# A change to a kernel

A Trainium2 kernel in Tile. Each change is traced through the code before it is run; then its result is given, and at the end why.

## The inputs

From the reference program:

~~~python
D_MODEL = 1024
BATCH = 1
SEQ = 1024
DEPTH = 1
DSW_GROUPS = ((128, 1), (512, 4), (2048, 16))
N_DSW_GROUPS = 3
DSW_HEADS_PER_GROUP = 4
DSW_HEAD_DIM = 64
DSW_BLOCK = 128
DSW_QKV_WIDTH = N_DSW_GROUPS * DSW_HEADS_PER_GROUP * DSW_HEAD_DIM
DSW_OUT_WIDTH = DSW_HEADS_PER_GROUP * DSW_HEAD_DIM
ROPE_THETA = 10000.0
GDN_HEADS = 8
GDN_HEAD_DIM = 128
GDN_WIDTH = GDN_HEADS * GDN_HEAD_DIM
GDN_CONV = 4
GDN_CHUNK = 64
D_FF = 2816
EPS = 1e-6
IN_WIDTHS = (DSW_QKV_WIDTH, DSW_QKV_WIDTH, DSW_QKV_WIDTH,
             3 * GDN_WIDTH,
             GDN_HEADS, GDN_HEADS,
             GDN_WIDTH,
             D_MODEL, D_MODEL)
D_IN = sum(IN_WIDTHS)
kernel_name = "hybrid_dilated_swa_gated_deltanet_macaron"
_drawn_inputs = setup_inputs
def setup_inputs(seed: int = 0) -> dict:
    key = jax.random.key(seed)
    ks = jax.random.split(key, 20)
    f32 = jnp.float32
    def nrm(k, shape, fan_in):
        return jax.random.normal(k, shape, f32) * (fan_in ** -0.5)
    def gain(k, shape):
        return 1.0 + 0.01 * jax.random.normal(k, shape, f32)
    dt = jnp.exp(jax.random.uniform(ks[9], (DEPTH, GDN_HEADS), f32, np.log(1e-3), np.log(1e-1)))
    return {
        "x": jax.random.normal(ks[0], (BATCH, SEQ, D_MODEL), f32),
        "ffn1_norm": gain(ks[1], (DEPTH, D_MODEL)),
        "ffn1_w_gate": nrm(ks[2], (DEPTH, D_MODEL, D_FF), D_MODEL),
        "ffn1_w_up": nrm(ks[3], (DEPTH, D_MODEL, D_FF), D_MODEL),
        "ffn1_w_down": nrm(ks[4], (DEPTH, D_FF, D_MODEL), D_FF),
        "mix_norm": gain(ks[5], (DEPTH, D_MODEL)),
        "w_in": nrm(ks[6], (DEPTH, D_MODEL, D_IN), D_MODEL),
        "gdn_conv_w": nrm(ks[7], (DEPTH, GDN_CONV, 3 * GDN_WIDTH), GDN_CONV),
        "gdn_a_log": jnp.log(jax.random.uniform(ks[8], (DEPTH, GDN_HEADS), f32, 1.0, 16.0)),
        "gdn_dt_bias": dt + jnp.log(-jnp.expm1(-dt)),
        "gdn_out_norm": gain(ks[10], (DEPTH, GDN_HEAD_DIM)),
        "w_branch_a": nrm(ks[11], (DEPTH, DSW_OUT_WIDTH, D_MODEL), DSW_OUT_WIDTH),
        "w_branch_b": nrm(ks[12], (DEPTH, GDN_WIDTH, D_MODEL), GDN_WIDTH),
        "w_out": nrm(ks[13], (DEPTH, D_MODEL, D_MODEL), D_MODEL),
        "ffn2_norm": gain(ks[14], (DEPTH, D_MODEL)),
        "ffn2_w_gate": nrm(ks[15], (DEPTH, D_MODEL, D_FF), D_MODEL),
        "ffn2_w_up": nrm(ks[16], (DEPTH, D_MODEL, D_FF), D_MODEL),
        "ffn2_w_down": nrm(ks[17], (DEPTH, D_FF, D_MODEL), D_FF),
        "final_norm": gain(ks[18], (D_MODEL,)),
    }
def setup_inputs(seed=0):
    import zlib
    import numpy as np
    out = dict(_drawn_inputs(seed))
    spreads = {}
    factors = {'ffn1_norm': 8.0,
     'mix_norm': 8.0,
     'gdn_out_norm': 8.0,
     'ffn2_norm': 8.0,
     'final_norm': 5.804}
    for name, (base, spread) in spreads.items():
        noise = np.random.default_rng([zlib.crc32(name.encode()), seed]).standard_normal(out[name].shape)
        drawn = base * np.exp(spread * noise) if base else spread * noise
        out[name] = __import__('jax').numpy.asarray(drawn.astype(out[name].dtype))
    for name, factor in factors.items():
        out[name] = (out[name] * factor).astype(out[name].dtype)
    return out
~~~

## The kernel

This version passes the check below. Parts that the changes do not touch are left out, as marked.

~~~python
from contextlib import ExitStack, contextmanager
import numpy as np
import concourse.bass as bass
import concourse.tile as tile
from concourse import mybir
F32 = mybir.dt.float32
F32R = mybir.dt.float32r
I32 = mybir.dt.int32
AF = mybir.ActivationFunctionType
ALU = mybir.AluOpType
AX = mybir.AxisListType
P = 128
T = 1024
D = 1024
DFF = 2816
KT = D // P
NT = T // P
EPS = 1e-6
NEG = -1.0e30
# ... lines 20 to 22 left out
C_LOG, C_GG, C_GA, C_GB = 5376, 5392, 6416, 7440
HEADS = 8
# ... lines 25 to 28 left out
def const_arrays():
# ... lines 30 to 38 left out
    band = (j[None, :] >= i[:, None]) & (j[None, :] <= i[:, None] + P)
    band = np.where(band, 0.0, NEG).astype(np.float32)
    pair = (i[:, None] % 2 == i[None, :] % 2) & (i[None, :] <= i[:, None])
    pair = np.where(pair, 0.0, NEG).astype(np.float32)
    incl = (i[:, None] <= i[None, :]).astype(np.float32)
    strict = (i[:, None] > i[None, :]).astype(np.float32)
    ident = np.eye(P, dtype=np.float32)
# ... lines 46 to 48 left out
    masks = np.concatenate([ident, incl, strict, unit.reshape(P, 256), band, pair], 1)
# ... lines 50 to 52 left out
BANKS = {"mm": 2, "tA": 2, "tM": 2, "tC": 2}
def psum(C, tag):
    return C.pp.tile([P, 512], F32, name=tag, tag=tag, bufs=BANKS[tag])
@contextmanager
def band(C, name):
    saved = C.tc.cur_priority
    C.tc.cur_priority = C.bands[name]
    yield
    C.bands[name] = C.tc.cur_priority
    C.tc.cur_priority = saved
TILES = {"ka": 9, "xp": 2, "U": 2, "Tm": 1, "vb": 1, "g": 1}
def t4(C, tag, dt=F32):
    return C.mx.tile([P, T + (32 if tag == "Tm" else 4)], dt, name=tag, tag=tag, bufs=TILES[tag])
def t4c(C, tag, dt=F32):
    return t4(C, tag, dt)[:, :T].rearrange("p (c t) -> p c t", t=P)
def rsqrt_cols(C, ssq, scale, eps, n, tag):
# ... lines 69 to 72 left out
    nc.vector.tensor_scalar(v, ssq, scale, eps, op0=ALU.mult, op1=ALU.add)
    yi = y.bitcast(I32)
    nc.vector.tensor_scalar(yi, v.bitcast(I32), 1, -1, op0=ALU.logical_shift_right, op1=ALU.bitwise_xor)
    nc.vector.tensor_tensor(out=yi, in0=yi, in1=C.magic[:, :n], op=ALU.add)
    for _ in range(3):
        nc.vector.tensor_tensor(out=t, in0=y, in1=y, op=ALU.mult)
        nc.vector.scalar_tensor_tensor(t, t, -0.5, v, op0=ALU.mult, op1=ALU.mult)
        nc.vector.scalar_tensor_tensor(y, t, 1.5, y, op0=ALU.add, op1=ALU.mult)
    return y, v
def load_w(C, parts, width):
# ... lines 83 to 88 left out
    nc.scalar.copy(H[:, :width], raw[:, :width])
    (nc.gpsimd if C.pool_split else nc.vector).tensor_tensor(out=L[:, :width], in0=raw[:, :width], in1=H[:, :width].bitcast(F32), op=ALU.subtract)
# ... lines 91 to 97 left out
def proj(C, wH, wL, a, tag, kt=KT, xH=None, xL=None, col=None, ps=None, n0=0, n=512):
    nc = C.nc
    xH = C.hH if xH is None else xH
    xL = C.hL if xL is None else xL
    col = a * 512 if col is None else col
    ps = psum(C, tag) if ps is None else ps
# ... lines 104 to 111 left out
    C.nc.vector.tensor_tensor(out=Ld, in0=src, in1=Hd.bitcast(F32), op=ALU.subtract)
def load_gain(C, g):
    gB = C.tp.tile([P, D], F32, name="gB", tag="gB", bufs=1)
    C.nc.sync.dma_start(gB, bass.AP(tensor=g.tensor, offset=g.offset, ap=[[0, P], [1, D]]))
    return gB
def rstd(C, x_t, pool):
    sq = pool.tile([P, D], F32, name="sq", tag="sq", bufs=1)
    ssq = C.tp.tile([P, 1], F32, name="ssq", tag="ssq", bufs=4)
    C.nc.scalar.activation(sq, x_t, AF.Square, accum_out=ssq)
    return rsqrt_cols(C, ssq, 1.0 / D, EPS, 1, "rn")[0]
def make_h(C, x_t, t, gB, pool, bufs, on_dve=False):
# ... lines 123 to 127 left out
    else:
        nc.gpsimd.tensor_tensor(out=xs, in0=x_t, in1=gB, op=ALU.mult)
        r = rstd(C, x_t, pool)
        nc.scalar.activation(xs, xs, AF.Copy, scale=r)
    def turn():
        for q in range(2):
            ps = psum(C, "tA")
            for f in range(4):
                nc.tensor.transpose(ps[:, f * P:f * P + P], xs[:, (q * 4 + f) * P:(q * 4 + f) * P + P], C.ident)
# ... lines 137 to 139 left out
def ff_split(C, src, n=512):
# ... lines 141 to 146 left out
    nc.scalar.copy(h, src)
# ... lines 148 to 157 left out
def ff_store(C, hid, f, a):
# ... lines 159 to 161 left out
    nc.scalar.copy(H, hid)
# ... lines 163 to 166 left out
    return C.ep.tile([P, 512], F32, name="e", tag="e", bufs=13)
def ff_plain(C, W, a, n=512, f0=0):
    nc = C.nc
    acc = [(psum(C, "mm"), psum(C, "tC")) for _ in W]
    for n0 in range(0, 512, n):
        for wpair, pair in zip(W, acc):
# ... lines 173 to 183 left out
def ff_blocks(C):
# ... lines 185 to 190 left out
    for k in range(4):
        r = []
        for kk, ts in ((k, lo), (k, hi), (4 + k, lo), (4 + k, hi)):
            v = ff_e(C)
            nc.vector.tensor_tensor(out=v, in0=hH[:, kk, ts].bitcast(F32), in1=hL[:, kk, ts].bitcast(F32), op=ALU.add)
            r.append(v)
# ... lines 197 to 204 left out
        keep.append(r21)
# ... lines 206 to 211 left out
QUAD_BANKS = ("mm", "tC", "tM")
def ff_pair(C, wg, wu, f0, B):
# ... lines 214 to 216 left out
    for w in (wg, wu):
        raw = ff_raw(C, cols(w, f0 * P, 256), 256)
        A.append([raw[:, q * 4:q * 4 + 4, m * P:m * P + P] for m in (0, 1) for q in (0, 1)])
    left = [{}, {}]
    s3 = [None, None]
    def prepare(n, i):
# ... lines 223 to 225 left out
        elif n == 6:
            s3[i] = C.ep.tile([P, 4, P], F32, name="s3", tag="s3", bufs=3)
            tt(out=s3[i], in0=a11, in1=a21, op=ALU.subtract)
            tt(out=a21, in0=a21, in1=a22, op=ALU.add)
# ... lines 230 to 242 left out
    for n, _, _ in STEPS:
# ... lines 244 to 248 left out
    for n, b, opens in STEPS:
        for i in (0, 1):
            if opens:
                banks[i][b] = psum(C, QUAD_BANKS[b])
# ... lines 253 to 260 left out
            if n == 1:
                p1[i] = ff_e(C)
                nc.scalar.copy(p1[i], ps)
            elif n == 6:
                u2[i] = ff_e(C)
                tt(out=u2[i], in0=ps, in1=p1[i], op=ALU.add)
            elif n == 7:
                u3[i] = ff_e(C)
                tt(out=u3[i], in0=ps, in1=p1[i], op=ALU.add)
                tt(out=u3[i], in0=banks[i][2], in1=u3[i], op=ALU.add)
# ... lines 271 to 282 left out
            elif n == 4:
                tt(out=p1[i], in0=ps, in1=p1[i], op=ALU.add)
# ... lines 285 to 289 left out
            elif n == 3:
                tt(out=u2[i], in0=ps, in1=u2[i], op=ALU.add)
# ... lines 292 to 296 left out
def ff_hidden(C, wg, wu, first=None):
    with C.tc.tile_pool(name="tb", bufs=1, reuse_waits="tile") as C.tb, C.tc.tile_pool(name="ep", bufs=1, reuse_waits="tile") as C.ep:
        if first is None:
# ... lines 300 to 310 left out
def ff_down(C, x_dram, wd, chunks, done):
    nc = C.nc
    acc = C.fp.tile([P, NT, D], F32, name="acc")
    f0 = 0
    def hid_tiles(p, n):
        out = []
        for nm, src in (("H", C.hdH), ("L", C.hdL)):
            v = C.fp.tile([P, 4, 256], F32R, name="hid" + nm, tag="hid" + nm, bufs=4)
            for k in range(n):
                nc.sync.dma_start(v[:, k].bitcast(F32), src[f0 + k][:, p * 256:p * 256 + 256])
            out.append(v)
# ... lines 322 to 325 left out
    def one(ci, t, nh, W, hid):
        n = len(W)
        ps = psum(C, "tC" if t % 2 else "mm")
        m = slice(t % 2 * P, t % 2 * P + P)
        seq = [(hid[x], k, w) for k in range(n) for x, w in ((0, 0), (0, 1), (1, 0))]
        for i, (hx, k, w) in enumerate(seq):
            nc.tensor.matmul(ps, hx[:, k, m], W[k][w], start=i == 0, stop=i == len(seq) - 1)
# ... lines 333 to 335 left out
        else:
            nc.vector.scalar_tensor_tensor(a, ps, 0.5, a, op0=ALU.mult, op1=ALU.add)
    for ci, n in enumerate(chunks):
        if ci < len(chunks) - 1:
            hid = None
            for nh in (0, 1):
                W = wtiles(nh, n)
                if hid is None:
                    hid = [hid_tiles(p, n) for p in range(4)]
                for t in range(NT):
                    one(ci, t, nh, W, hid[t // 2])
        else:
            Ws = [wtiles(0, n), wtiles(1, n)]
            hid = [hid_tiles(p, n) for p in range(4)]
            for t in range(NT):
# ... lines 351 to 353 left out
        if ci == 1:
            for t in range(NT):
                xt = C.fp.tile([P, D], F32, name="xt", tag="xg", bufs=3)
                nc.sync.dma_start(xt, x_dram[t * P:t * P + P])
                nc.vector.tensor_tensor(out=acc[:, t], in0=acc[:, t], in1=xt, op=ALU.add)
        f0 += n
def consts(C, I):
    nc = C.nc
    C.ident = C.cp.tile([P, P], F32, name="ident")
    nc.sync.dma_start(C.ident, I["masks"][:, 0:P])
    C.magic = C.cp.tile([P, 16], I32, name="magic")
    nc.vector.memset(C.magic, 0x5f3759df + 1)
def seq_tokens(t, rows, b, prev=False):
    return t[rows, (b - 1 if prev else b) * P:(b + 1) * P]
def values(C, I, w_in, g):
    nc = C.nc
    n = 272 if g == 0 else 256
    W = []
    V = []
    with band(C, "bulk"):
        k0 = 0
        for nk in ((3, 3, 2) if g == 0 else (4, 4)):
            ks = slice(k0, k0 + nk)
            def part(a, b, nk=nk):
                return lambda r: r[:, :nk * n].rearrange("p (k n) -> p k n", n=n)[:, :, a:b]
            parts = [(part(0, 256), cols(w_in, C_VA + g * 256, 256)[:, ks, :])]
            if g == 0:
                parts.append((part(256, 272), cols(w_in, C_LOG, 16)[:, ks, :]))
            H, L = load_w(C, parts, nk * n)
            W += [(H[:, i * n:i * n + n], L[:, i * n:i * n + n]) for i in range(nk)]
            k0 += nk
        for b in range(NT):
            if g == 0 and b % 4 == 0:
                Vt = t4(C, "ka")[:, :T].rearrange("p (b n) -> p b n", n=256)
            ps = psum(C, "mm")
            for k in range(KT):
                for i, (h, w) in enumerate(((C.hH, 0), (C.hH, 1), (C.hL, 0))):
                    nc.tensor.matmul(ps[:, :n], h[:, k, b * P:b * P + P], W[k][w],
                                     start=k == 0 and i == 0, stop=k == KT - 1 and i == 2)
            if g == 0:
                nc.scalar.copy(Vt[:, b % 4, :], ps[:, :256])
# ... lines 395 to 401 stand in the diff
            V = [None] * NT
            for q in range(2):
                Vt = t4(C, "ka")[:, :T].rearrange("p (b n) -> p b n", n=256)
                if g == 1:
                    src = C.vd[0][q * 512:q * 512 + 512, :].rearrange("(i r) f -> i r f", r=4)
                else:
                    src = C.vd[1].rearrange("(i r) f -> i r f", r=8)[:, q * 4:q * 4 + 4, :]
                nc.sync.dma_start(Vt, src)
                for r in range(4):
                    V[2 * r + q if g == 1 else q * 4 + r] = Vt[:, r, :]
    return V
def decay_cols(C, I):
    nc = C.nc
    n = NT * HEADS
    def col(name, dt=F32):
        return C.mx.tile([P, NT, HEADS], dt, name=name)
    pool = t4(C, "g")
    used = [0]
    def tmp(name, n=NT * HEADS):
        used[0] += n
        v = pool[:, used[0] - n:used[0]]
        return v.rearrange("p (c h) -> p c h", h=HEADS) if name else v
    prm = tmp("prm", 2 * HEADS)
    for i, nm in enumerate(("gdn_dt_bias", "gdn_a_log")):
        src = I[nm]
        nc.sync.dma_start(prm[:, i, :], bass.AP(tensor=src.tensor, offset=src.offset, ap=[[0, P], [1, HEADS]]))
    C.beta = col("beta")
# ... lines 429 to 432 left out
    nc.scalar.activation(e, t, AF.Exp)
    nc.vector.tensor_scalar(w, e, 1.0, None, op0=ALU.add)
# ... lines 435 to 438 left out
    nc.vector.tensor_tensor(out=u, in0=C.logit[:, :, 8:16], in1=prm[:, 0:1, :].to_broadcast([P, NT, HEADS]), op=ALU.add)
# ... lines 440 to 442 left out
    nc.scalar.activation(e2, t2, AF.Exp)
    nc.vector.tensor_scalar(w2, e2, 1.0, None, op0=ALU.add)
    nc.vector.tensor_scalar(t2, w2, -1.0, None, op0=ALU.add)
# ... lines 446 to 449 left out
    nc.vector.tensor_tensor(out=t2, in0=t2, in1=w2, op=ALU.add)
    nc.vector.scalar_tensor_tensor(u, u, 0.0, t2, op0=ALU.max, op1=ALU.add)
    nc.scalar.activation(prm[:, 1, :], prm[:, 1, :], AF.Exp)
    nc.vector.scalar_tensor_tensor(g, u, -1.0, prm[:, 1:2, :].to_broadcast([P, NT, HEADS]), op0=ALU.mult, op1=ALU.mult)
    C.gH, C.gL = col("gH", F32R), col("gL", F32R)
# ... lines 455 to 459 left out
    ps = psum(C, "tA")
    for i, m in enumerate((C.incl, C.strict, ones)):
        nc.tensor.matmul(ps[:, i * n:i * n + n], m, g2, start=True, stop=True)
    ex = C.mx.tile([P, 3, NT, HEADS], F32, name="ex")
    nc.scalar.activation(ex.rearrange("p a c h -> p (a c h)"), ps[:, :3 * n], AF.Exp)
    C.eG, C.eS, C.eGl = ex[:, 0], ex[:, 1], ex[:, 2]
    C.neG = col("neG")
    nc.vector.tensor_scalar(C.neG, C.eG, -1.0, None, op0=ALU.mult)
def rope_tile(C, w_in, c0, g):
    nc = C.nc
    raw, sw, out = t4(C, "xp")[:, :T], t4(C, "vb")[:, :T], t4(C, "ka")[:, :T]
    with band(C, "bulk"):
        H, L = load_w2(C, cols(w_in, c0), KT, P)
        for a in (0, 1):
            ps = proj(C, H, L, a, "mm")
            nc.scalar.copy(raw[:, a * 512:a * 512 + 512], ps)
    with band(C, "att"):
# ... lines 477 to 480 left out
        if g == 0:
            nc.vector.tensor_tensor(out=out, in0=raw, in1=sw, op=ALU.add)
        elif g == 1:
            for n in range(2):
                o = out.rearrange("p (r n i) -> p r n i", r=4, n=2)[:, :, n]
                a, b = [v[:, n * 512:n * 512 + 512].rearrange("p (i r) -> p r i", r=4) for v in (raw, sw)]
                nc.vector.tensor_tensor(out=o, in0=a, in1=b, op=ALU.add)
        else:
            a, b = [v.rearrange("p (i r) -> p r i", r=8) for v in (raw, sw)]
            nc.vector.tensor_tensor(out=out.rearrange("p (r i) -> p r i", r=8), in0=a, in1=b, op=ALU.add)
    return out
def attention_pair(C, w_in, g, hp, V):
    nc = C.nc
    q = rope_tile(C, w_in, C_QA + g * 256 + hp * P, g)
    k = rope_tile(C, w_in, C_KA + g * 256 + hp * P, g)
    with band(C, "att"):
        for b in range(NT):
# ... lines 498 to 534 stand in the diff
                dst = dst[b * P:b * P + P, :]
            elif g == 1:
                r, n = b // 2, b % 2
                dst = dst.rearrange("(i r) f -> r i f", r=4)[r, n * P:n * P + P, :]
            else:
                dst = dst.rearrange("(i r) f -> r i f", r=8)[b]
            nc.sync.dma_start(dst, o)
def combine(C):
    nc = C.nc
    for t in range(NT):
        oc = C.ms.tile([P, 792], F32, name="oc", tag="xs", bufs=2).rearrange("p (g q f) -> p g q f", g=3, q=2)
# ... lines 546 to 554 stand in the diff
        nc.scalar.activation(e, e, AF.Exp, scale=0.125)
        nc.vector.tensor_tensor(out=z, in0=e, in1=l, op=ALU.mult)
        nc.vector.tensor_tensor(out=M, in0=z[:, 0:1], in1=z[:, 1:2], op=ALU.add)
# ... lines 558 to 564 stand in the diff
        yv = y.rearrange("p (q f) -> p q f", q=2)
        nc.vector.tensor_tensor(out=yv, in0=oc[:, 0, :, 0:128], in1=oc[:, 1, :, 0:128], op=ALU.add)
        nc.vector.tensor_tensor(out=yv, in0=yv, in1=oc[:, 2, :, 0:128], op=ALU.add)
# ... lines 568 to 574 stand in the diff
    nc = C.nc
    with band(C, "bulk"):
        H, L = load_w2(C, cols(w_in, c0), KT, P)
        for a in (0, 1):
            pg = proj(C, H, L, a, "mm")
            m = C.ms.tile([P, 512], F32, name="gt", tag="gt", bufs=1)
            nc.scalar.copy(m, pg)
            nc.sync.dma_start(dst[:, a * 512:a * 512 + 512], m)
def gdn_conv(C, w_in, c0, ti, out):
    nc = C.nc
    xp = t4(C, "xp")
    with band(C, "bulk"):
        H, L = load_w2(C, cols(w_in, c0), KT, P)
        nc.gpsimd.memset(xp[:, 0:3], 0.0)
        for a in (0, 1):
            ps = proj(C, H, L, a, "mm")
            nc.scalar.copy(xp[:, 3 + a * 512:3 + a * 512 + 512], ps)
    for q in range(2):
        o = out[:, q * 4:q * 4 + 4, :]
        for i in range(4):
            x = xp[:, i + q * 512:i + q * 512 + 512].rearrange("p (c t) -> p c t", t=P)
            w = C.cw[:, 24 * i + ti:24 * i + ti + 1]
            if i == 0:
                nc.scalar.activation(o, x, AF.Copy, scale=w)
            else:
                nc.vector.scalar_tensor_tensor(o, x, w, o, op0=ALU.mult, op1=ALU.add)
        nc.scalar.activation(o, o, AF.Silu)
def ssq_tokens(C, src, kd, out):
    nc = C.nc
    for q in range(2):
        ps = psum(C, "tA")
# ... lines 606 to 612 stand in the diff
            nc.scalar.copy(kd[:, q * 4:q * 4 + 4, :], v)
def gdn_segments(C, h):
    nc = C.nc
    segs = []
    for q in range(2):
        sg = C.ms.tile([P, 2, 4, P], F32R, name="seg", tag="xs", bufs=2)
        for i, gx in enumerate((C.gH, C.gL)):
            nc.vector.tensor_tensor(out=sg[:, i], in0=C.incl.unsqueeze(1).to_broadcast([P, 4, P]),
                                    in1=gx[:, q * 4:q * 4 + 4, h].bitcast(F32).unsqueeze(2).to_broadcast([P, 4, P]), op=ALU.mult)
        segs.append(sg)
    return segs
def gdn_decay(C, segs):
    nc = C.nc
    Dm = C.tp.tile([P, NT, P], F32, name="Dm", tag="gB", bufs=1)
    for q, sg in enumerate(segs):
        ps = psum(C, "tA")
# ... lines 629 to 631 left out
        nc.scalar.activation(d, ps.rearrange("p (c t) -> p c t", t=P), AF.Exp)
        nc.gpsimd.affine_select(out=d, in_=d, pattern=[[0, 4], [1, P]], compare_op=ALU.is_ge, fill=0.0,
                                base=0, channel_multiplier=-1)
    return Dm
def gdn_inverse_blocks(C, N, h):
    nc = C.nc
    nb, ud = C.nbd[h % 2], C.ud[h % 2]
    for b in range(4):
        dst = bass.AP(tensor=nb.tensor, offset=nb.offset + b * 8192, ap=[[32, 32], [1024, 8], [1, 32]])
        nc.sync.dma_start(dst, N[b * 32:b * 32 + 32, :, b * 32:b * 32 + 32])
    M = t4(C, "Tm")
# ... lines 643 to 650 stand in the diff
    Mh = M[:, :1056].rearrange("p (h r) -> p h r", r=528)
    for i in range(1, 32):
        n = i + 1
        if i < 16:
            mv = Mh[:, :, i:i + 32 * i + 1:32].unsqueeze(2).to_broadcast([P, 2, 4, n])
            v = pr[:, :8 * n].rearrange("p (h x j) -> p h x j", h=2, x=4)
            nc.vector.tensor_tensor(out=v, in0=Th[:, :, :, 0:n], in1=mv, op=ALU.mult)
            nc.vector.tensor_reduce(out=Th[:, :, :, i], in_=v, axis=AX.X, op=ALU.add)
        else:
            mv = M[:, i:i + 32 * i + 1:32].unsqueeze(1).to_broadcast([P, 4, n])
            v = pr[:, :4 * n].rearrange("p (x j) -> p x j", x=4)
            nc.vector.tensor_tensor(out=v, in0=Tx[:, 0:4, 0:n], in1=mv, op=ALU.mult)
            nc.vector.tensor_reduce(out=Tx[:, 0:4, i], in_=v, axis=AX.X, op=ALU.add)
# ... lines 664 to 668 left out
    for b in range(4):
        src = bass.AP(tensor=ud.tensor, offset=ud.offset + b * 8192, ap=[[32, 32], [1024, 8], [1, 32]])
        nc.sync.dma_start(Um[b * 32:b * 32 + 32, :, b * 32:b * 32 + 32], src)
    Tm = t4c(C, "Tm")
    nc.vector.transpose(Tm.rearrange("p c t -> p (c t)"), Um.rearrange("p c t -> p (c t)"))
    return Tm, Um
def gdn_merge(C, N, Tm, Um):
    nc = C.nc
    def rows(ps, n):
        return ps[:, :4 * n].rearrange("p (c t) -> p c t", t=n)
# ... lines 679 to 685 stand in the diff
        nc.vector.tensor_copy(W[hi], ps[hi, :256].rearrange("p (c t) -> p c t", t=32))
    ps = psum(C, "tM")
    for lo, hi in quads:
        for c in range(NT):
            nc.tensor.matmul(ps[hi, c * 32:c * 32 + 32], Um[hi, c, hi], W[hi, c, :], start=True, stop=True)
        nc.vector.tensor_copy(Tm[hi, :, lo], ps[hi, :256].rearrange("p (c t) -> p c t", t=32))
        nc.vector.transpose(Um[lo, :, hi], Tm[hi, :, lo])
    Ws = []
    for q in range(2):
# ... lines 695 to 701 stand in the diff
        ps = psum(C, "tM")
        for c in range(4):
            nc.tensor.matmul(ps[:64, c * 64:c * 64 + 64], Ws[q][64:, c, :], Um[64:, q * 4 + c, 64:], start=True, stop=True)
        nc.scalar.copy(Um[:64, half[q], 64:], rows(ps, 64)[:64])
class Head:
    pass
def gdn_keys(C, w_in, h, Dm):
    nc = C.nc
# ... lines 710 to 716 stand in the diff
        ssq_tokens(C, X.k, X.kd, ssq[:, 0:8])
        X.q = t4c(C, "ka")
# ... lines 719 to 725 stand in the diff
        nc.vector.tensor_tensor(out=s, in0=s, in1=C.beta[:, :, h], op=ALU.mult)
        nc.vector.tensor_tensor(out=X.nk, in0=rs[:, 0:8], in1=sv[:, 0:8], op=ALU.mult)
        nc.vector.tensor_tensor(out=ks, in0=s, in1=C.eS[:, :, h], op=ALU.mult)
        nc.vector.tensor_scalar(X.so, rs[:, 8:16], float(P) ** -0.5, None, op0=ALU.mult)
        nc.vector.tensor_scalar(ns, s, -1.0, None, op0=ALU.mult)
        X.N, X.A = t4c(C, "ka"), t4c(C, "ka")
        for src, dst, sc in ((X.k, X.N, ns), (X.q, X.A, s)):
            for q in range(2):
                ps = psum(C, "tA")
                for i in range(4):
                    c = q * 4 + i
                    nc.tensor.matmul(ps[:, i * P:i * P + P], X.k[:, c, :], src[:, c, :], start=True, stop=True)
                for i in range(4):
                    c = q * 4 + i
                    nc.vector.scalar_tensor_tensor(dst[:, c, :], ps[:, i * P:i * P + P], sc[:, c:c + 1], Dm[:, c, :],
                                                   op0=ALU.mult, op1=ALU.mult)
        nc.gpsimd.tensor_tensor(out=X.kd, in0=X.kd, in1=ks.unsqueeze(2).to_broadcast([P, NT, P]), op=ALU.mult)
    return X
def gdn_inverse(C, X):
    with band(C, f"h{X.h}"):
        Tm, X.U = gdn_inverse_blocks(C, X.N, X.h)
        gdn_merge(C, X.N, Tm, X.U)
def gdn_values(C, w_in, X):
    nc = C.nc
    h = X.h
    with band(C, f"h{h}"):
        vT = C.ms.tile([P, NT, P], F32, name="vT", tag="xs", bufs=2)
        gdn_conv(C, w_in, C_VB + h * P, 16 + h, vT)
        X.vb = t4c(C, "vb")
        for q in range(2):
            ps = psum(C, "tA")
            for c in range(4):
                nc.tensor.transpose(ps[:, c * P:c * P + P], vT[:, q * 4 + c, :], C.ident)
            nc.vector.tensor_tensor(out=X.vb[:, q * 4:q * 4 + 4, :], in0=ps.rearrange("p (c t) -> p c t", t=P),
                                    in1=X.nk[:, q * 4:q * 4 + 4].unsqueeze(2).to_broadcast([P, 4, P]), op=ALU.mult)
def gdn_gate(C, w_in, X):
    nc = C.nc
    h = X.h
    with band(C, "bulk"):
        H, L = load_w2(C, cols(w_in, C_GG + h * P), KT, P)
        X.g = t4(C, "g")[:, :T]
        for a in (0, 1):
            pg = proj(C, H, L, a, "mm")
            nc.scalar.activation(X.g[:, a * 512:a * 512 + 512], pg, AF.Silu)
def gdn_scan(C, X):
# ... lines 771 to 777 stand in the diff
        for c in range(NT):
            if S is None:
                R = X.vb[:, c, :]
            else:
                pk = psum(C, "tC")
                nc.tensor.matmul(pk[:, :P], X.k[:, c, :], S, start=True, stop=True)
                R = sc("R")
                nc.vector.scalar_tensor_tensor(R, pk[:, :P], C.neG[:, c, h:h + 1], X.vb[:, c, :], op0=ALU.mult, op1=ALU.add)
                pq = psum(C, "tC")
                nc.tensor.matmul(pq[:, :P], X.q[:, c, :], S, start=True, stop=True)
                qs = sc("qs")
                nc.scalar.activation(qs, pq[:, :P], AF.Copy, scale=C.eG[:, c, h:h + 1])
            pv = psum(C, "tC")
            nc.tensor.matmul(pv[:, :P], X.U[:, c, :], R, start=True, stop=True)
            v2 = sc("v2")
            nc.vector.tensor_copy(v2, pv[:, :P])
            if c < NT - 1:
                pS = psum(C, "tC")
                nc.tensor.matmul(pS[:, :P], X.kd[:, c, :], v2, start=True, stop=True)
                Sn = sc("S")
                if S is None:
                    nc.vector.tensor_copy(Sn, pS[:, :P])
                else:
                    nc.vector.scalar_tensor_tensor(Sn, S, C.eGl[:, c, h:h + 1], pS[:, :P], op0=ALU.mult, op1=ALU.add)
            po = psum(C, "tC")
            nc.tensor.matmul(po[:, :P], X.A[:, c, :], v2, start=True, stop=True)
            if S is None:
                nc.vector.tensor_copy(o[:, c, :], po[:, :P])
            else:
# ... lines 807 to 815 stand in the diff
        nc.vector.tensor_tensor(out=so2[:, 0], in0=so2[:, 0], in1=so2[:, 1], op=ALU.mult)
        ro, _ = rsqrt_cols(C, so2[:, 0], 1.0 / P, EPS, NT, "ro")
        nc.vector.tensor_tensor(out=ro, in0=ro, in1=X.so, op=ALU.mult)
        nc.vector.tensor_tensor(out=o, in0=o, in1=ro.unsqueeze(2).to_broadcast([P, NT, P]), op=ALU.mult)
        for q in range(2):
            ps = psum(C, "tC")
            for c in range(4):
                nc.tensor.transpose(ps[:, c * P:c * P + P], o[:, q * 4 + c, :], C.ident)
            sl = slice(q * 512, q * 512 + 512)
            nc.vector.scalar_tensor_tensor(X.g[:, sl], ps, C.gon, X.g[:, sl], op0=ALU.mult, op1=ALU.mult)
        nc.sync.dma_start(C.ybd[h], X.g)
def gdn_consts(C, I):
    nc = C.nc
    m = C.mx.tile([P, 896], F32, name="masks")
    nc.sync.dma_start(m, I["masks"][:, P:P + 896])
    c0 = 0
    for n, w in (("incl", P), ("strict", P), ("unit", 2 * P), ("band", 2 * P), ("pair", P)):
        setattr(C, n, m[:, c0:c0 + w])
        c0 += w
    C.strictR = C.mx.tile([P, P], F32R, name="strictR")
    nc.vector.tensor_copy(C.strictR, C.strict)
    raw = C.ms.tile([P, D], F32, name="xs", tag="xs", bufs=2)
    src = I["gdn_conv_w"]
    nc.sync.dma_start(raw[:96, :P], bass.AP(tensor=src.tensor, offset=src.offset, ap=[[P, 96], [1, P]]))
    ps = psum(C, "tA")
    nc.tensor.transpose(ps[:, :96], raw[:96, :P], C.ident[:96, :96])
    C.cw = C.mx.tile([P, 96], F32, name="cw")
    nc.vector.tensor_copy(C.cw, ps[:, :96])
    C.gon = C.mx.tile([P, 1], F32, name="gon")
    src = I["gdn_out_norm"]
    nc.sync.dma_start(C.gon, bass.AP(tensor=src.tensor, offset=src.offset, ap=[[1, P], [1, 1]]))
def mixer(C, tc, I):
    nc = C.nc
    w_in = I["w_in"]
    base = tc.cur_priority
    C.bands = {"att": base, "bulk": base + 400000}
    for h in range(HEADS):
        C.bands[f"h{h}"] = base + 100000 + 20000 * h
    gates = [(C_GA + f * P, C.sgad[f]) for f in range(8)] + [(C_GB + f * P, C.sgbd[f]) for f in range(8)]
    def fill(n):
        for _ in range(n):
            if gates:
                gate_tile(C, w_in, *gates.pop(0))
    def decay(h, n=0):
        with band(C, f"h{h}"):
            segs = gdn_segments(C, h)
        fill(n)
        with band(C, "bulk"):
            return gdn_decay(C, segs)
    with tc.tile_pool(name="mx", bufs=1, reuse_waits="tile") as C.mx:
        C.logit = C.mx.tile([P, NT, 16], F32, name="logit")
        with band(C, "att"):
            gdn_consts(C, I)
            rope = [t4(C, tag)[:, :T] for tag in ("U", "Tm")]
# ... lines 870 to 902 stand in the diff
    nc = C.nc
    late = []
    with tc.tile_pool(name="mp", bufs=1, reuse_waits="tile") as mp:
        mH = mp.tile([P, 8, 512], F32R, name="mH")
        mL = mp.tile([P, 8, 512], F32R, name="mL")
        yaH, yaL = [mH[:, i:i + 4, :].rearrange("p (k t) n -> p k (t n)", t=2) for i in (0, 4)]
        for a in (0, 1):
            ya = C.ms.tile([P, 2, 512], F32, name="yal", tag="xs", bufs=2)
            ts = slice(a * 512, a * 512 + 512)
            nc.sync.dma_start(ya, C.yad[:, :, ts])
# ... lines 913 to 915 left out
        for f in range(8):
            if f % 4 == 0:
                H, L = load_w2(C, I["w_branch_a"][:, f * P:f * P + 512].rearrange("(k p) n -> p k n", p=P), 2, 512)
            w = slice(f % 4 * P, f % 4 * P + P)
            for a in (0, 1):
                pa = proj(C, H[:, :, w], L[:, :, w], a, "tC" if a else "mm", kt=2, xH=yaH, xL=yaL)
                nc.scalar.copy(branch_a(f, a), pa)
# ... lines 923 to 925 left out
        for a in (0, 1):
            ts = slice(a * 512, a * 512 + 512)
            for f in range(8):
# ... lines 929 to 932 left out
                H, L = load_w2(C, cols(I["w_branch_b"], f * P), KT, P)
                pb = proj(C, H, L, a, "tC" if f % 2 else "mm")
                nc.vector.tensor_tensor(out=sg[:, 0], in0=sg[:, 0], in1=branch_a(f, a), op=ALU.mult)
                nc.vector.tensor_tensor(out=sg[:, 1], in0=sg[:, 1], in1=pb, op=ALU.mult)
                nc.vector.tensor_tensor(out=sg[:, 0], in0=sg[:, 0], in1=sg[:, 1], op=ALU.add)
# ... lines 938 to 941 left out
            for nh in (0, 1):
                W = []
                for k2 in range(0, 8, 2):
                    H, L = load_w2(C, I["w_out"][k2 * P:k2 * P + 256, nh * 512:nh * 512 + 512].rearrange("(k p) n -> p k n", p=P), 2, 512)
                    W += [(H[:, 0], L[:, 0]), (H[:, 1], L[:, 1])]
                for t in range(4):
                    ps = psum(C, "tC" if t % 2 else "mm")
                    m = slice(t * P, t * P + P)
                    seq = [(mx, k, w) for k in range(8) for mx, w in ((mH, 0), (mH, 1), (mL, 0))]
                    for i, (mx, k, w) in enumerate(seq):
                        nc.tensor.matmul(ps, mx[:, k, m], W[k][w], start=i == 0, stop=i == len(seq) - 1)
                    xs = x2[:, a * 4 + t, nh * 512:nh * 512 + 512]
                    nc.vector.tensor_tensor(out=xs, in0=xs, in1=ps, op=ALU.add)
                    if nh == 1:
                        nc.sync.dma_start(C.x2d[(a * 4 + t) * P:(a * 4 + t) * P + P, :], x2[:, a * 4 + t])
                        late.append(make_h(C, x2[:, a * 4 + t, :], a * 4 + t, gB2, mp, 3))
# ... lines 958 to 961 left out
def open_pools(C, tc, st):
    C.nc = tc.nc
    C.tc = tc
    C.pool_split = False
    C.cp = st.enter_context(tc.tile_pool(name="cp", bufs=1))
    C.hp = st.enter_context(tc.tile_pool(name="hp", bufs=1))
    C.tp = st.enter_context(tc.tile_pool(name="tp", bufs=2))
    C.pp = st.enter_context(tc.tile_pool(name="pp", bufs=1, space=bass.MemoryType.PSUM))
    C.dp = st.enter_context(tc.tile_pool(name="dp", bufs=1, space=bass.MemoryType.DRAM))
    C.hH = C.hp.tile([P, KT, T], F32R, name="hH")
    C.hL = C.hp.tile([P, KT, T], F32R, name="hL")
    C.x1d = C.dp.tile([T, D], F32, name="x1d")
    C.x2d = C.dp.tile([T, D], F32, name="x2d")
    C.hdH = [C.dp.tile([P, T], F32, name=f"hdH{f}") for f in range(NF)]
    C.hdL = [C.dp.tile([P, T], F32, name=f"hdL{f}") for f in range(NF)]
    C.od = [C.dp.tile([T, 2, 132], F32, name=f"od{g}") for g in range(3)]
    C.vd = [C.dp.tile([T, 256], F32, name=f"vd{g}") for g in (1, 2)]
    C.yad = C.dp.tile([P, 2, T], F32, name="yad")
    C.sgad = [C.dp.tile([P, T], F32, name=f"sgad{f}") for f in range(8)]
    C.sgbd = [C.dp.tile([P, T], F32, name=f"sgbd{f}") for f in range(8)]
    C.ybd = [C.dp.tile([P, T], F32, name=f"ybd{f}") for f in range(8)]
    C.nbd = [C.dp.tile([32, 1024], F32, name=f"nbd{f}") for f in range(2)]
    C.ud = [C.dp.tile([32, 1024], F32, name=f"ud{f}") for f in range(2)]
def layer(tc, I, out):
    C = Kern()
    nc = tc.nc
    def pool(name):
        return tc.tile_pool(name=name, bufs=1, reuse_waits="tile")
    with ExitStack() as st:
        open_pools(C, tc, st)
        with pool("wp") as C.wp:
            with pool("s1") as sp:
                xs = [sp.tile([P, D], F32, name="xin", tag="xin", bufs=8) for _ in range(NT)]
                nc.sync.dma_start(xs[0], I["x"][0:P])
                gB = load_gain(C, I["ffn1_norm"])
                consts(C, I)
                for t in range(NT):
                    if t:
                        nc.sync.dma_start(xs[t], I["x"][t * P:t * P + P])
                    make_h(C, xs[t], t, gB, sp, 8, t % 2 == 0)()
                    if t == 1:
                        W = [ff_tiles(C, I[w], 0) for w in ("ffn1_w_gate", "ffn1_w_up")]
            ff_hidden(C, I["ffn1_w_gate"], I["ffn1_w_up"], list(zip(*W)))
            gm = load_gain(C, I["mix_norm"])
            with pool("f1") as C.fp:
                late = []
                def done1(t, x):
                    nc.sync.dma_start(C.x1d[t * P:t * P + P, :], x)
                    late.append(make_h(C, x, t, gm, C.fp, 3))
                    if t:
                        late.pop(0)()
                ff_down(C, I["x"], I["ffn1_w_down"], CHUNKS1, done1)
                for turn in late:
                    turn()
        with pool("wp2") as C.wp, pool("ms") as C.ms:
            C.pool_split = True
            mixer(C, tc, I)
            C.pool_split = False
            with pool("x2") as xp2:
                x2 = xp2.tile([P, NT, D], F32, name="x2")
                gB2 = load_gain(C, I["ffn2_norm"])
                merge_out(C, tc, I, x2, gB2)
        with pool("wp3") as C.wp:
            ff_hidden(C, I["ffn2_w_gate"], I["ffn2_w_up"])
            with pool("f2") as C.fp:
                gF = load_gain(C, I["final_norm"])
                def done2(t, x):
# ... lines 1029 to 1031 left out
                    nc.scalar.activation(y[:, :512], y[:, :512], AF.Copy, scale=r)
# ... lines 1033 to 1035 left out
                ff_down(C, C.x2d, I["ffn2_w_down"], CHUNKS2, done2)
_INS = ["x", "ffn1_norm", "ffn1_w_gate", "ffn1_w_up", "ffn1_w_down", "mix_norm", "w_in", "gdn_conv_w",
# ... lines 1038 to 1057 left out
~~~

## The check

Each version is built for the chip and then run in the instruction-level simulator with its race detector on. The run must end, and the outputs must be finite and agree with the reference within bounds. A version can fail by a data race, a semaphore race, a deadlock, NaN or inf, wrong values, a read of memory that it has not written, or a refusal by the build. The simulator fills memory that was never written with NaN and refuses most reads of bytes that still belong to an earlier tile. Tile gives a tile its slot at its first write; tiles of one tag take their slots in the order in which the code first writes them, while other ready work may be reordered; a deadlock over slots is found when the kernel is built. The race detector takes semaphore waits and drains, with what follows from them, as order. Queue order serves between TensorE's matmuls and transposes, except in the row-tile case below; on another engine it does not order a compute instruction's write after an earlier compute instruction's read, whatever the distance. It also counts as data races, when nothing orders them, two engines on one PSUM bank and 32-partition quadrant, reads included; two matmuls from different row tiles of one tiling mode into one bank and quadrant; and two Pool instructions in which different Q7 cores both read or both write the same 16 partitions, the cores being counted from each operand's start partition. A wait on an engine's compute instruction covers its earlier compute instructions. Most reads of SBUF or PSUM bytes last written under another tensor's name are refused, padding included.

## Change 1, to the kernel above

~~~diff
--- before.py
+++ after.py
@@ -395,7 +395,7 @@
                 nc.vector.tensor_copy(C.logit[:, b, :], ps[:, 256:272])
                 V.append(Vt[:, b % 4, :])
             else:
-                v = C.mx.tile([P, 256], F32, name="vs", tag="sc", bufs=7)
+                v = C.at.tile([P, 256], F32, name="vs", tag="vs", bufs=2)
                 nc.scalar.copy(v, ps[:, :256])
                 nc.sync.dma_start(C.vd[g - 1][b * P:b * P + P, :], v)
         if g:
@@ -498,37 +498,36 @@
             prev = (g == 0 and b > 0) or (g == 1 and b % 2 == 1)
             nk = 256 if prev else P
             mask = C.pair if g == 2 else (C.band if prev else C.band[:, P:])
-            o = C.mx.tile([P, 132], F32, name="o", tag="o", bufs=3)
-            nm = C.mx.tile([P, 2], F32, name="nm", tag="nm", bufs=3)
-            Ps = []
+            nj = nk // P
+            o = C.at.tile([P, 132], F32, name="o", tag="o", bufs=3)
+            nm = C.at.tile([P, 2], F32, name="nm", tag="nm", bufs=3)
+            s = C.at.tile([P, 2, 256], F32, name="s", tag="s", bufs=3)
+            ps = [psum(C, "tC") for _ in range(2)]
             for h in range(2):
                 rows = slice(h * 64, h * 64 + 64)
-                ps = psum(C, "tC")
-                nc.tensor.matmul(ps[:, :nk], seq_tokens(q, rows, b), seq_tokens(k, rows, b, prev),
+                nc.tensor.matmul(ps[h][:, :nk], seq_tokens(q, rows, b), seq_tokens(k, rows, b, prev),
                                  start=True, stop=True)
-                s = C.mx.tile([P, 256], F32, name="s", tag="sc", bufs=7)
-                nc.vector.tensor_tensor_reduce(s[:, :nk], ps[:, :nk], mask, 1.0, NEG, op0=ALU.add, op1=ALU.max,
+            for h in range(2):
+                nc.vector.tensor_tensor_reduce(s[:, h, :nk], ps[h][:, :nk], mask, 1.0, NEG, op0=ALU.add, op1=ALU.max,
                                                accum_out=o[:, 128 + h:129 + h])
-                Ps.append(s)
             nc.vector.tensor_scalar(nm, o[:, 128:130], -0.125, None, op0=ALU.mult)
+            for h in range(2):
+                nc.scalar.activation(s[:, h, :nk], s[:, h, :nk], AF.Exp, bias=nm[:, h:h + 1], scale=0.125,
+                                     accum_out=o[:, 130 + h:131 + h])
+            pt = psum(C, "tM")
+            for h in range(2):
+                for j in range(nj):
+                    c = (h * nj + j) * P
+                    nc.tensor.transpose(pt[:, c:c + P], s[:, h, j * P:j * P + P], C.ident)
+            pT = C.at.tile([P, 512], F32, name="pT", tag="pT", bufs=2)
+            nc.vector.tensor_copy(pT[:, :2 * nk], pt[:, :2 * nk])
             po = psum(C, "tA")
             for h in range(2):
-                s = Ps[h]
-                nc.scalar.activation(s[:, :nk], s[:, :nk], AF.Exp, bias=nm[:, h:h + 1], scale=0.125,
-                                     accum_out=o[:, 130 + h:131 + h])
-                pt = psum(C, "tM")
-                for j in range(nk // P):
-                    nc.tensor.transpose(pt[:, j * P:j * P + P], s[:, j * P:j * P + P], C.ident)
-                pT = C.mx.tile([P, 256], F32, name="pT", tag="sc", bufs=7)
-                if h % 2:
-                    nc.vector.tensor_copy(pT[:, :nk], pt[:, :nk])
-                else:
-                    nc.scalar.copy(pT[:, :nk], pt[:, :nk])
-                for j in range(nk // P):
+                for j in range(nj):
                     vb = b - 1 + j if prev else b
                     c = hp * P + h * 64
-                    nc.tensor.matmul(po[:, h * 64:h * 64 + 64], pT[:, j * P:j * P + P], V[vb][:, c:c + 64],
-                                     start=j == 0, stop=j == nk // P - 1)
+                    nc.tensor.matmul(po[:, h * 64:h * 64 + 64], pT[:, (h * nj + j) * P:(h * nj + j) * P + P],
+                                     V[vb][:, c:c + 64], start=j == 0, stop=j == nj - 1)
             nc.scalar.copy(o[:, :P], po[:, :P])
             dst = C.od[g][:, hp, :]
             if g == 0:
@@ -546,9 +545,9 @@
         for g in range(3):
             nc.sync.dma_start(oc[:, g], C.od[g][t * P:t * P + P])
         m, l = oc[:, :, :, 128:130], oc[:, :, :, 130:132]
-        M = C.mx.tile([P, 1, 2, 2], F32, name="cM", tag="cM", bufs=2)
-        e = C.mx.tile([P, 3, 2, 2], F32, name="ce", tag="ce", bufs=2)
-        z = C.mx.tile([P, 3, 2, 2], F32, name="cz", tag="cz", bufs=2)
+        M = C.gd.tile([P, 1, 2, 2], F32, name="cM", tag="cM", bufs=2)
+        e = C.gd.tile([P, 3, 2, 2], F32, name="ce", tag="ce", bufs=2)
+        z = C.gd.tile([P, 3, 2, 2], F32, name="cz", tag="cz", bufs=2)
         nc.vector.tensor_tensor(out=M, in0=m[:, 0:1], in1=m[:, 1:2], op=ALU.max)
         nc.vector.tensor_tensor(out=M, in0=M, in1=m[:, 2:3], op=ALU.max)
         nc.vector.tensor_tensor(out=e, in0=m, in1=M.to_broadcast([P, 3, 2, 2]), op=ALU.subtract)
@@ -558,7 +557,7 @@
         nc.vector.tensor_tensor(out=M, in0=M, in1=z[:, 2:3], op=ALU.add)
         nc.vector.reciprocal(M, M)
         nc.vector.tensor_tensor(out=e, in0=e, in1=M.to_broadcast([P, 3, 2, 2]), op=ALU.mult)
-        y = C.mx.tile([P, 256], F32, name="cy", tag="sc", bufs=7)
+        y = C.gd.tile([P, 256], F32, name="cy", tag="cy", bufs=2)
         for q in range(2):
             ov = oc[:, :, q, 0:128].rearrange("p g (h d) -> p g h d", d=64)
             nc.vector.tensor_tensor(out=ov, in0=ov, in1=e[:, :, q, :].unsqueeze(3).to_broadcast([P, 3, 2, 64]), op=ALU.mult)
@@ -568,7 +567,7 @@
         ps = psum(C, "tA")
         for f in range(2):
             nc.tensor.transpose(ps[:, f * P:f * P + P], y[:, f * P:f * P + P], C.ident)
-        yT = C.mx.tile([P, 2, P], F32, name="yT", tag="sc", bufs=7)
+        yT = C.gd.tile([P, 2, P], F32, name="yT", tag="cy", bufs=2)
         nc.scalar.copy(yT, ps[:, :256].rearrange("p (f t) -> p f t", t=P))
         nc.sync.dma_start(C.yad[:, :, t * P:t * P + P], yT)
 def gate_tile(C, w_in, c0, dst):
@@ -606,7 +605,7 @@
         for c in range(4):
             nc.tensor.transpose(ps[:, c * P:c * P + P], src[:, q * 4 + c, :], C.ident)
         v = ps.rearrange("p (c t) -> p c t", t=P)
-        sq = C.mx.tile([P, 4, P], F32, name="sq", tag="sq", bufs=1)
+        sq = C.gd.tile([P, 4, P], F32, name="sq", tag="sq", bufs=1)
         nc.scalar.activation(sq, v, AF.Square)
         nc.vector.tensor_reduce(out=out[:, q * 4:q * 4 + 4], in_=sq, axis=AX.X, op=ALU.add)
         if kd is not None:
@@ -643,8 +642,8 @@
     for g in range(4):
         nc.sync.dma_start(M[g * 32:g * 32 + 32, :T], nb)
     nc.vector.memset(M[:, 0:T:33], 1.0)
-    Tb = C.mx.tile([P, 288], F32, name="fsT", tag="fsT", bufs=1)
-    pr = C.mx.tile([P, 128], F32, name="fsP", tag="fsP", bufs=1)
+    Tb = C.gd.tile([P, 288], F32, name="fsT", tag="fsT", bufs=1)
+    pr = C.gd.tile([P, 128], F32, name="fsP", tag="fsP", bufs=1)
     Tx = Tb[:, :256].rearrange("p (x i) -> p x i", i=32)
     nc.gpsimd.tensor_copy(Tb[:, :256], C.unit)
     Th = Tb.rearrange("p (h r) -> p h r", r=144)[:, :, :128].rearrange("p h (x i) -> p h x i", i=32)
@@ -679,7 +678,7 @@
     half = (slice(0, 4), slice(4, 8))
     quads = [(slice(b, b + 32), slice(b + 32, b + 64)) for b in (0, 64)]
     ps = psum(C, "tM")
-    W = C.mx.tile([P, NT, 32], F32, name="W", tag="W", bufs=2)
+    W = C.gd.tile([P, NT, 32], F32, name="W", tag="W", bufs=2)
     for lo, hi in quads:
         for c in range(NT):
             nc.tensor.matmul(ps[hi, c * 32:c * 32 + 32], N[lo, c, hi], Tm[lo, c, lo], start=True, stop=True)
@@ -695,7 +694,7 @@
         ps = psum(C, "tM")
         for c in range(4):
             nc.tensor.matmul(ps[64:, c * 64:c * 64 + 64], N[:64, q * 4 + c, 64:], Tm[:64, q * 4 + c, :64], start=True, stop=True)
-        W = C.mx.tile([P, 4, 64], F32, name="W", tag="W", bufs=2)
+        W = C.gd.tile([P, 4, 64], F32, name="W", tag="W", bufs=2)
         nc.vector.tensor_copy(W[64:], rows(ps, 64)[64:])
         Ws.append(W)
     for q in range(2):
@@ -710,7 +709,7 @@
     X = Head()
     X.h = h
     with band(C, f"h{h}"):
-        ssq = C.mx.tile([P, 16], F32, name="gssq", tag="gssq", bufs=2)
+        ssq = C.gd.tile([P, 16], F32, name="gssq", tag="gssq", bufs=2)
         X.k = t4c(C, "ka")
         gdn_conv(C, w_in, C_KB + h * P, 8 + h, X.k)
         X.kd = t4c(C, "ka")
@@ -719,7 +718,7 @@
         gdn_conv(C, w_in, C_QB + h * P, h, X.q)
         ssq_tokens(C, X.q, None, ssq[:, 8:16])
         rs, sv = rsqrt_cols(C, ssq, 1.0, EPS, 16, "rg")
-        cl = C.mx.tile([P, 5, NT], F32, name="cl", tag="cl", bufs=2)
+        cl = C.gd.tile([P, 5, NT], F32, name="cl", tag="cl", bufs=2)
         s, X.nk, ks, X.so = cl[:, 0], cl[:, 1], cl[:, 2], cl[:, 3]
         ns = cl[:, 4]
         nc.vector.tensor_tensor(out=s, in0=rs[:, 0:8], in1=rs[:, 0:8], op=ALU.mult)
@@ -771,7 +770,7 @@
     nc = C.nc
     h = X.h
     def sc(name):
-        return C.mx.tile([P, 256], F32, name=name, tag="sc", bufs=7)[:, :P]
+        return C.gd.tile([P, P], F32, name=name, tag="sc", bufs=9)
     with band(C, f"h{h}"):
         S = None
         o = X.vb
@@ -807,9 +806,9 @@
                 nc.vector.tensor_tensor(out=o[:, c, :], in0=po[:, :P], in1=qs, op=ALU.add)
             if c < NT - 1:
                 S = Sn
-        so2 = C.mx.tile([P, 2, NT], F32, name="so2", tag="so2", bufs=2)
+        so2 = C.gd.tile([P, 2, NT], F32, name="so2", tag="so2", bufs=2)
         for q in range(2):
-            sq = C.mx.tile([P, 4, P], F32, name="sq", tag="sq", bufs=1)
+            sq = C.gd.tile([P, 4, P], F32, name="sq", tag="sq", bufs=1)
             nc.scalar.activation(sq, o[:, q * 4:q * 4 + 4, :], AF.Square)
             nc.vector.tensor_reduce(out=so2[:, 0, q * 4:q * 4 + 4], in_=sq, axis=AX.X, op=ALU.add)
         nc.vector.tensor_tensor(out=so2[:, 1], in0=X.so, in1=X.so, op=ALU.mult)
@@ -870,33 +869,35 @@
             for i in range(2):
                 nc.sync.dma_start(rope[i], I["rope"][:, i * T:i * T + T])
             C.cosT, C.sinT = rope
-        n = 0
-        for g in range(3):
-            V = values(C, I, w_in, g)
-            if g == 0:
-                with band(C, "att"):
-                    decay_cols(C, I)
-            for hp in range(2):
-                attention_pair(C, w_in, g, hp, V)
-                fill(FILL[0][n])
-                n += 1
-        X = gdn_keys(C, w_in, 0, decay(0))
-        with band(C, "att"):
-            combine(C)
-        gdn_inverse(C, X)
-        gdn_values(C, w_in, X)
-        for h in range(HEADS):
-            Y = None
-            if h < HEADS - 1:
-                Y = gdn_keys(C, w_in, h + 1, decay(h + 1, FILL[1][h]))
-            gdn_gate(C, w_in, X)
-            if h == HEADS - 1:
-                fill(len(gates))
-            gdn_scan(C, X)
-            if Y is not None:
-                gdn_inverse(C, Y)
-                gdn_values(C, w_in, Y)
-            X = Y
+        with tc.tile_pool(name="at", bufs=1, reuse_waits="tile") as C.at:
+            n = 0
+            for g in range(3):
+                V = values(C, I, w_in, g)
+                if g == 0:
+                    with band(C, "att"):
+                        decay_cols(C, I)
+                for hp in range(2):
+                    attention_pair(C, w_in, g, hp, V)
+                    fill(FILL[0][n])
+                    n += 1
+        with tc.tile_pool(name="gd", bufs=1, reuse_waits="tile") as C.gd:
+            X = gdn_keys(C, w_in, 0, decay(0))
+            with band(C, "att"):
+                combine(C)
+            gdn_inverse(C, X)
+            gdn_values(C, w_in, X)
+            for h in range(HEADS):
+                Y = None
+                if h < HEADS - 1:
+                    Y = gdn_keys(C, w_in, h + 1, decay(h + 1, FILL[1][h]))
+                gdn_gate(C, w_in, X)
+                if h == HEADS - 1:
+                    fill(len(gates))
+                gdn_scan(C, X)
+                if Y is not None:
+                    gdn_inverse(C, Y)
+                    gdn_values(C, w_in, Y)
+                X = Y
     tc.cur_priority = base + 800000
 FILL = ((0, 0, 0, 0, 0, 2), (1, 1, 1, 1, 1, 1, 2))
 def merge_out(C, tc, I, x2, gB2):
~~~

### Trace

1. Hunks in order.
- `values`: `v` moves to pool `at`, tag `vs`, 2 slots.
- `attention_pair`: `o`, `nm` move to `at`; `s` becomes [P,2,256], 3 slots; two `tC` tiles; one `tM` tile `pt` for both heads; `pT` is [P,512], 2 slots, copied once on VectorE.
- `combine`: `cM`, `ce`, `cz` move to `gd`; `y` and `yT` share tag `cy`, 2 slots.
- `ssq_tokens`, `gdn_inverse_blocks`, `gdn_merge`, `gdn_keys`: `sq`, `fsT`, `fsP`, `W`, `gssq`, `cl` move to `gd`.
- `gdn_scan`: `sc` becomes [P,P], 9 slots, in `gd`; `so2`, `sq` move.
- `mixer`: scoped pools `at` and `gd` open in turn inside `mx`.

2. Scope of the names. `C.at` is used by `values` and `attention_pair`, both called inside the `at` block. `C.gd` is used by `combine`, `ssq_tokens` and the `gdn_*` functions that take tiles from it, all called inside the `gd` block. `decay(0)` takes tiles from `ms` and `tp`; `gate_tile` takes `gt` from `ms`. What crosses the boundary includes `C.beta`, `C.eG`, `C.gH` (all `mx`) and `C.od` (DRAM). `V` comes from `t4(C, "ka")`, also `mx`. No tile of `at` is read after its pool closes.

3. The score matmuls. `rows = slice(h * 64, h * 64 + 64)` puts head 0 on partitions 0-63 and head 1 on 64-127: two row tiles, adjacent on TensorE. Can they share a bank? The Trainium skill, "PSUM — Partial Sum Buffer", states that different row tiles must not write one bank at the same time. `ps = [psum(C, "tC") for _ in range(2)]` gives two tiles of 2 KiB each; `ps[0]` is still unread when `ps[1]` is written, so both are live and they take the two `tC` banks. On the next block, each matmul takes a bank only after the `tensor_tensor_reduce` that read it, and that read waited on the earlier matmul. So even a swap of banks between heads is ordered by semaphores.

4. Slots of `tC`. `BANKS["tC"]` is 2 and two tiles are needed. The release of `ps[0]` needs its reduce, which needs slots for `s` and `o` (3 each). Those are freed by earlier blocks through `tM`, `pT` and `tA`. `fill` and `values` use `mm` only. Nothing holding `tC` waits on a later `tC` tile, so no cycle forms here.

5. Columns of `pt` and `pT`, with `c = (h * nj + j) * P`.
- g=0, b=0: `prev` false, nk=128, nj=1, c = 0, 128; the copy covers 256 columns, all written.
- g=0, b=3: nk=256, nj=2, c = 0, 128, 256, 384; the copy covers 512 columns, exactly one bank. `vb` = 2, 3.
- g=1, b=7: `prev` true, same columns, `vb` = 6, 7.
- g=2, b=7: nj=1, mask `C.pair`, `vb` = 7.
The matmul reads `pT[:, (h * nj + j) * P: ...]`, the same index. `s[:, h, j * P:j * P + P]` stays inside `:nk`, which the reduce wrote. Each transpose overwrites its own columns and nothing accumulates in `pt`. The single VectorE copy reads all four regions and so follows every transpose. The removed ScalarE copy takes only its own waits with it.

6. Accumulation in `po`. Two groups share one bank: head 0 in columns 0-63, head 1 in 64-127, each with `start=j == 0`. Does the second start spoil the first? The same skill page says a starting matmul clears the bank's written-bits and leaves the data. The code order is h0j0, h0j1, h1j0, h1j1. A fault needs h1j0 between h0j0 and h0j1. All four now read one `pT` tile and become ready together, in the same band with priorities in code order; `V[vb]` for h0j1 is also needed in the usual order, but h1j0 reads `V[b-1]` while h0j1 reads `V[b]`. For g=0 these lie in different `Vt` tiles at b=4, so a later `V[b]` could matter if the builder did not keep writes to `po` in order. All four write the tile `po`, and the same exposure to `V[b]` depends only on bank-level write dependencies, which the Tile layer tracks on `po`. The order stands, and head 0 is complete before its bits are cleared.

7. The tile `o`. VectorE writes columns 128-129 by `accum_out`; `nm` reads both after the second reduce; ScalarE writes 130-131 and 0-127; the DMA reads all 132. Every column has a writer. The in-place `Exp` on `s[:, h, :nk]` reads PSUM nowhere, and each reduce has one PSUM input. The two Exp instructions write separate halves of `s` and separate columns of `o`. All operands remain legal.

8. Tag `cy`, 2 slots. Trip t=0: `y0` takes slot A, is read by two transposes; `yT0` takes slot B. Trip 1: `y1` needs A, freed after the transposes of trip 0; `yT1` needs A, freed after the transposes of trip 1, or B, freed by the DMA to `C.yad`. Trip 7 repeats this. `yT` needs only the `tA` tile, not a third slot. Both tiles are 1 KiB and fully written before reading: `yv` covers 256 columns, `yT` likewise. The chain serialises but closes.

9. Tag `sc` in `gd`. A middle chunk holds `S`, `R`, `qs`, `v2`, `Sn`: five live of nine. Each is written whole ([P,P]) before it is read. Tag `vs`: `v` is written by `nc.scalar.copy` and freed by its DMA, two slots suffice.

10. Space, bytes per partition. The old `sc` tag held 7 × 1024 = 7168, beside `o` 3 × 528, `sq` 2048, `fsT` 1152, `fsP` 512, `W` 2 × 1024 and small tiles: about 15.2 KiB in `mx`. New `at`: `vs` 2048, `o` about 1600, `nm` under 400, `s` 6144, `pT` 4096: about 14.2 KiB. New `gd`: `cy` 2048, `sq` 2048, `fsT` 1152, `fsP` 512, `W` 2048, `sc` 9 × 512 = 4608, small tiles about 1.5 KiB at most: under 14 KiB. The pools are open in turn, so the peak does not grow.

11. Reuse of `at` bytes by `gd`. The first `gd` writes (`sq`, `gssq`) land where attention tiles lived and must wait for their release; both pools carry `reuse_waits="tile"`. Can attention wait on GDN work that waits on `gd`? Shared tags are `ka`, `xp`, `vb`, `tA`, `tM`, `tC`. Tiles of one tag are first written in code order, and every call of `values` and `attention_pair` precedes `gdn_keys`, so these receive their slots first. A `tA` tile in `ssq_tokens` held for `sq` comes after every `po`. The dependencies point backwards only. Lines 643-668 are partly left out; `Tb` columns 256-287 get no printed writer, while the printed reads are `Th[:, :, :, 0:n]`, in a view at offsets 0-127 and 144-271, and `Tx[:, 0:4, 0:n]`. The second half reaches column 144 + 96 + 15 = 255 for n ≤ 16, inside the 256 written.

12. Weighing. No step reached a failure. The riskiest access is the pair of adjacent row-tile matmuls, closed by `ps = [psum(C, "tC") for _ in range(2)]` with two banks. Smaller risks remain in the hand-over from `at` to `gd` and in the order of the `po` groups. The version is expected to pass.

Verdict before the run: it passes the check (chance of passing: 85 in 100).

### Result

The version passed the check. It also gave the right result on a Trainium2 chip.

## Why change 1 passed

A near version failed with a data race:

~~~text
PsumBankConflict: PSUM bank conflict (core 0): PE WRITE(tC_6358) and the earlier PE WRITE(tC_6358) both use PSUM bank 4, partitions 0-31, and nothing orders them: the earlier instruction is PE instruction #3594 and engine PE is only synchronized with PE instructions through #3564. PSUM collision: two Tensor Engine matmuls from different row tiles (stationary operands at SBUF partitions 0 and 64, tiling mode 64x128) write the same PSUM bank quadrant (partitions 0-127 and 0-127) without ordering. The PE array runs different row tiles of one tiling mode concurrently; on trn2 this is NRT error 1004 (PSUM_COLLISION) at 4 or more fp32 columns per matmul and silently wrong sums at 1-2 columns.
[cut]
~~~

From that version to this one:

~~~diff
--- before.py
+++ after.py
@@ -503,11 +503,11 @@
             nm = C.at.tile([P, 2], F32, name="nm", tag="nm", bufs=3)
             s = C.at.tile([P, 2, 256], F32, name="s", tag="s", bufs=3)
-            ps = psum(C, "tC").rearrange("p (h n) -> p h n", n=256)
+            ps = [psum(C, "tC") for _ in range(2)]
             for h in range(2):
                 rows = slice(h * 64, h * 64 + 64)
-                nc.tensor.matmul(ps[:, h, :nk], seq_tokens(q, rows, b), seq_tokens(k, rows, b, prev),
+                nc.tensor.matmul(ps[h][:, :nk], seq_tokens(q, rows, b), seq_tokens(k, rows, b, prev),
                                  start=True, stop=True)
             for h in range(2):
-                nc.vector.tensor_tensor_reduce(s[:, h, :nk], ps[:, h, :nk], mask, 1.0, NEG, op0=ALU.add, op1=ALU.max,
+                nc.vector.tensor_tensor_reduce(s[:, h, :nk], ps[h][:, :nk], mask, 1.0, NEG, op0=ALU.add, op1=ALU.max,
                                                accum_out=o[:, 128 + h:129 + h])
             nc.vector.tensor_scalar(nm, o[:, 128:130], -0.125, None, op0=ALU.mult)
~~~

The place most exposed is the pair of score matmuls in `attention_pair`. `rows = slice(h * 64, h * 64 + 64)` puts the operands of head 0 at partition 0 and those of head 1 at partition 64, so they are two row tiles, issued back to back on TensorE. The rule comes from the Trainium skill, "PSUM — Partial Sum Buffer": different row tiles must not write one bank at the same time. The message states the same rule.

The line `ps = [psum(C, "tC") for _ in range(2)]` keeps it right. It gives each head its own [P, 512] tile, both are live until their `tensor_tensor_reduce`, and `BANKS` grants `tC` two banks.

The near version had `ps = psum(C, "tC").rearrange("p (h n) -> p h n", n=256)`, so both heads wrote `ps[:, h, :nk]` in one tile. The message names two PE writes of `tC_6358` in bank 4, with stationary operands at partitions 0 and 64 in mode 64x128. Disjoint columns did not help, since the conflict is counted by bank and quadrant. The message gives error 1004 on trn2 for this; no run of the near version on a chip is shown.

The trace in hindsight. Step 3 decided it: it found the two row tiles and closed the risk on the two `tC` tiles, the line that separates this version from the failing one.

Steps 10 and 11 hold a false or overstated detail, neither of which changes the verdict. Step 6 credits the order of the writes to `po` to bank-level write dependencies; between two TensorE writes to one bank of one tile these give queue order only, which is enough for `po`, while the near version failed on two such writes from different row tiles. Step 10 gives `at` about 14.2 KiB, while its own figures sum to about 14,300 bytes, just under 14 KiB. Step 11's list of shared tags is incomplete: `mm`, `U`, `Tm` and `g`, among others, are also used on both sides of the hand-over.

Step 6 rested on Tile keeping the four writes to `po` in code order; the correct values in the simulator and on the chip agree with that for this build. Step 11 rested on `reuse_waits="tile"` and on partly left-out lines around `Tb`; the pass settles the hand-over from `at` to `gd`. Step 10 estimated the small tiles, and the build accepted the space.

To carry over. When a change places matmuls of one tiling mode whose operands start at different partitions (here 0 and 64) next to each other on TensorE, check that they do not write one PSUM bank and quadrant with nothing to order them; here each writes its own live PSUM tile, and the tag has a bank for each. Separate columns of one bank do not keep them apart.
